# A change to a kernel

A Trainium2 kernel in Tile. Each change is traced through the code before it is run; then its result is given, and at the end why.

## The inputs

From the reference program:

~~~python
D_MODEL = 1024
BATCH = 1
SEQ = 1024
DEPTH = 1
CTX_LEN = 256
GRID_W = 64
RET_HEADS = 4
RET_DK = 128
RET_DV = 128
RET_QK = RET_HEADS * RET_DK
RET_V = RET_HEADS * RET_DV
DIFF_HEADS = 4
DIFF_HD = 64
DIFF_DV = 2 * DIFF_HD
DIFF_QK = DIFF_HEADS * 2 * DIFF_HD
DIFF_V = DIFF_HEADS * DIFF_DV
MIX_WIDTH = RET_V + DIFF_V
IN_COLS = 2 * RET_QK + 2 * RET_V + 2 * DIFF_QK + DIFF_V
D_FF = 2816
CONV_WIDTH = 3
CHUNK = 128
Q_BLOCK = 128
ROPE_BASE = 10000.0
EPS = 1e-6
GN_EPS = 1e-5
N_MOD = 6
kernel_name = "hybrid_retention_diffattn_dit_layer"
_drawn_inputs = setup_inputs
def setup_inputs(seed: int = 0) -> dict:
    key = jax.random.key(seed)
    ks = jax.random.split(key, 20)
    f32 = jnp.float32
    D = D_MODEL
    a = 5.0 + jnp.arange(RET_HEADS, dtype=f32)
    base_logit = jnp.log(2.0 ** a - 1.0)
    return {
        "x": jax.random.normal(ks[0], (BATCH, SEQ, D), f32),
        "c": jax.random.normal(ks[1], (BATCH, D), f32),
        "ctx": jax.random.normal(ks[2], (BATCH, CTX_LEN, D), f32),
        "c_ctx": jax.random.normal(ks[3], (D,), f32),
        "w_mod": jax.random.normal(ks[4], (DEPTH, D, N_MOD * D), f32) * (0.5 * D ** -0.5),
        "b_mod": jax.random.normal(ks[5], (DEPTH, N_MOD * D), f32) * 0.02,
        "norm1_g": 1.0 + 0.02 * jax.random.normal(ks[6], (DEPTH, D), f32),
        "w_in": jax.random.normal(ks[7], (DEPTH, D, IN_COLS), f32) * D ** -0.5,
        "ret_decay_logit": base_logit[None, None, :] + 0.1 * jax.random.normal(ks[8], (DEPTH, 2, RET_HEADS), f32),
        "ret_gn_g": 1.0 + 0.02 * jax.random.normal(ks[9], (DEPTH, 2, RET_V), f32),
        "diff_lambda": 0.1 * jax.random.normal(ks[10], (DEPTH, 4, DIFF_HD), f32),
        "diff_subln_g": 1.0 + 0.02 * jax.random.normal(ks[11], (DEPTH, DIFF_V), f32),
        "w_out": jax.random.normal(ks[12], (DEPTH, MIX_WIDTH, D), f32) * MIX_WIDTH ** -0.5,
        "norm2_g": 1.0 + 0.02 * jax.random.normal(ks[13], (DEPTH, D), f32),
        "w_up": jax.random.normal(ks[14], (DEPTH, D, 2 * D_FF), f32) * D ** -0.5,
        "conv_w": jax.random.normal(ks[15], (DEPTH, CONV_WIDTH, 2 * D_FF), f32) * CONV_WIDTH ** -0.5,
        "conv_b": 0.02 * jax.random.normal(ks[16], (DEPTH, 2 * D_FF), f32),
        "w_down": jax.random.normal(ks[17], (DEPTH, D_FF, D), f32) * D_FF ** -0.5,
        "final_g": 1.0 + 0.02 * jax.random.normal(ks[18], (D,), f32),
    }
def setup_inputs(seed=0):
    import zlib
    import numpy as np
    out = dict(_drawn_inputs(seed))
    spreads = {}
    factors = {'norm1_g': 6.214,
     'ret_gn_g': 8.0,
     'diff_lambda': 5.072,
     'diff_subln_g': 8.0,
     'norm2_g': 8.0,
     'conv_b': 8.0,
     'final_g': 2.903}
    for name, (base, spread) in spreads.items():
        noise = np.random.default_rng([zlib.crc32(name.encode()), seed]).standard_normal(out[name].shape)
        drawn = base * np.exp(spread * noise) if base else spread * noise
        out[name] = __import__('jax').numpy.asarray(drawn.astype(out[name].dtype))
    for name, factor in factors.items():
        out[name] = (out[name] * factor).astype(out[name].dtype)
    return out
~~~

## The kernel

This version passes the check below. Parts that the changes do not touch are left out, as marked.

~~~python
import itertools
from contextlib import ExitStack, nullcontext
import concourse.bass as bass
import concourse.tile as tile
from concourse import mybir
from concourse._compat import with_exitstack
F32 = mybir.dt.float32
F32R = mybir.dt.float32r
BF16 = mybir.dt.bfloat16
AF = mybir.ActivationFunctionType
ALU = mybir.AluOpType
AX = mybir.AxisListType
PSUM = bass.MemoryType.PSUM
DRAM = bass.MemoryType.DRAM
P = 128
D = 1024
KD = D // P
L = 1024
NT = L // P
LC = 256
NTC = LC // P
# ... lines 22 to 32 left out
COL_BMOD = 16
COL_N1 = 64
# ... lines 35 to 38 left out
NCOLS = COL_CB + 44
# ... lines 40 to 75 left out
):
    nc = tc.nc
    mm = nc.tensor.matmul
    kp = ctx.enter_context(tc.tile_pool(name="kp", bufs=1))
    edge = ctx.enter_context(tc.tile_pool(name="edge", bufs=1, side="right"))
    dr = ctx.enter_context(tc.tile_pool(name="dr", bufs=1, space=DRAM))
    cl = kp.tile([P, NCOLS], F32, name="cl")
# ... lines 83 to 104 left out
    def passes(ps, lt, rt, first, last, more=False):
        lh, ll = lt
        rh, rl = rt
        mm(ps, lh, rh, start=first, stop=False, skip_group_check=more)
        mm(ps, lh, rl, start=False, stop=False, skip_group_check=more)
        mm(ps, ll, rh, start=False, stop=last, skip_group_check=more)
# ... lines 111 to 118 left out
    M = NF // 2
    a_d = [[dr.tile([P, 2, 512], F32, name=f"ad{i}_{m}") for m in range(M)] for i in range(3)]
    a_d.append([dr.tile([P, 2, 512], F32, name=f"ad3_{m}") for m in range((M + 1) // 2)])
# ... lines 122 to 126 left out
    with ExitStack() as p1:
        pctx = p1.enter_context(ExitStack())
        first = ExitStack()
        xr = first.enter_context(tc.tile_pool(name="xr", bufs=1, side="right"))
        hp = p1.enter_context(tc.tile_pool(name="hp", bufs=1))
        psx = p1.enter_context(ExitStack())
        pst = psx.enter_context(tc.tile_pool(name="pst1", bufs=3, space=PSUM, side="right"))
        psl = p1.enter_context(ExitStack())
        ps_a = psl.enter_context(tc.tile_pool(name="psa1", bufs=2, space=PSUM))
        psbS = psx.enter_context(ExitStack())
        ps_b = psbS.enter_context(tc.tile_pool(name="psb1", bufs=3, space=PSUM))
        banks = dict(mm=itertools.cycle([ps_b] * 3 + [ps_a] * 2))
        def mm_tile(name):
            return next(banks["mm"]).tile([P, 512], F32, name=name, tag="mm")
        def tr_tile(shape, name):
            return next(banks["tr"]).tile(shape, F32, name=name, tag="tr")
        ev = p1.enter_context(tc.tile_pool(name="ev", bufs=2))
        wp = p1.enter_context(tc.tile_pool(name="wp", bufs=5))
        hT = [[hp.tile([P, KD, 512], F32R, name=f"hT{a}{i}") for i in range(2)] for a in range(2)]
        xs0 = [xr.tile([P, D], F32, name=f"xs{t}") for t in range(4)]
        cT = []
        sm = hp.tile([P, 16], F32, name="sm")
        mcol = hp.tile([P, KD, 2, 2], F32, name="mcol")
        csil = hp.tile([P, KD, 2], F32, name="csil")
        nc.scalar.activation(csil.rearrange("p k t -> p (k t)"), cl[:, COL_C : COL_C + 16], AF.Silu)
        def split_slice(src, pool):
            raw = wr.tile([P, 2, 512], F32, name="raw")
            nc.sync.dma_start(out=raw, in_=src)
            whi = pool.tile([P, 2, 512], F32R, name="whi")
            wlo = pool.tile([P, 2, 512], F32R, name="wlo")
            nc.scalar.copy(whi, raw)
            nc.vector.tensor_tensor(out=wlo, in0=raw, in1=r32(whi), op=ALU.subtract)
            return whi, wlo
        def stream_parts(b):
            sl = []
            def more():
                kk = len(sl)
                sl.append(split_slice(w_in[b][:, 2 * kk : 2 * kk + 2, :], m2p if (b, kk) in ((5, 1), (2, 3)) else wp))
            def get(k, c0, c1):
                return tuple(t[:, k % 2, c0:c1] for t in sl[k // 2])
            return get, more
        def stream_block(b):
            get, more = stream_parts(b)
            for _ in range(KD // 2):
                more()
            return get
        rp = p1.enter_context(tc.tile_pool(name="rp", bufs=1))
        late = p1.enter_context(ExitStack())
        wr = late.enter_context(tc.tile_pool(name="wr", bufs=2))
        def lat_lhs(t, k):
            return tuple(hT[a][t // 4][:, k, (t % 4) * P : (t % 4 + 1) * P] for a in range(2))
        def ctx_lhs(t, k):
            return tuple(cT[a][:, k, t * P : (t + 1) * P] for a in range(2))
# ... lines 180 to 190 left out
        def dv_row(c):
            return dv_d[c * P : (c + 1) * P, :].rearrange("p (h e) -> p h e", h=H)
        class Pair:
            def __init__(self, n):
                self.h, self.g = divmod(n, NT // 2)
                self.qk = rt.tile([P, 2, 2, P], F32, name="qk")
                nc.sync.dma_start(out=self.qk, in_=rqk_d[self.h][:, :, 2 * self.g * P : (2 * self.g + 2) * P].rearrange("p i (s l) -> p i s l", s=2))
            def score(self):
# ... lines 199 to 202 left out
                nc.gpsimd.tensor_tensor(out=self.qq, in0=self.qk[:, 0].unsqueeze(2).to_broadcast(over), in1=qd[:, self.h].unsqueeze(1).to_broadcast(over), op=ALU.mult)
                pc = tr_tile([P, 2, P], "pc2")
                for s in range(2):
                    mm(pc[:, s, :], self.qk[:, 1, s, :], self.qk[:, 0, s, :], start=True, stop=True)
                self.sc = rt.tile(over, F32, name="sc")
                nc.vector.tensor_tensor(out=self.sc, in0=pc.unsqueeze(2).to_broadcast(over), in1=dec[:, self.h].unsqueeze(1).to_broadcast(over), op=ALU.mult)
            def output(self, s):
                if s == 0:
                    self.po = tr_tile([P, 2, 2, P], "po")
                for d in range(2):
                    mm(self.po[:, s, d, :], self.sc[:, s, d, :], self.v[:, s, :], start=True, stop=False)
                    mm(self.po[:, s, d, :], self.qq[:, s, d, :], states_at[self.h][d][:, 2 * self.g + s, :], start=False, stop=True)
            def squares(self):
                self.o = rt.tile([P, 2, 2, P], F32, name="o")
                nc.scalar.copy(self.o, self.po)
# ... lines 218 to 221 left out
                nc.scalar.activation(self.ss, self.ss, AF.Identity, bias=geps)
                nc.gpsimd.tensor_tensor(out=self.ss, in0=self.ss, in1=mhalf[:, :4], op=ALU.pow)
            def gate(self):
                for i in range(4):
                    o = self.o[:, i // 2, i % 2, :]
                    nc.vector.scalar_tensor_tensor(out=o, in0=o, scalar=self.ss[:, i : i + 1], in1=gn[:, i % 2, self.h * P : (self.h + 1) * P], op0=ALU.mult, op1=ALU.mult)
                self.y = rt.tile([P, 2, P], F32, name="y")
                nc.gpsimd.tensor_tensor(out=self.y, in0=self.o[:, :, 0, :], in1=self.o[:, :, 1, :], op=ALU.add)
                last_y[:] = [nc.gpsimd.tensor_tensor(out=self.y, in0=self.y, in1=self.sg, op=ALU.mult)]
            def turn(self):
# ... lines 232 to 235 left out
                nc.scalar.copy(yr[:, 0], pt)
# ... lines 237 to 240 left out
        def states(heads):
# ... lines 242 to 246 left out
            def load_until(n):
                for i in range(len(kvs), min(n, len(seq))):
                    h, d, g, _ = seq[i]
                    kvs.append(kvs[-1] if g == 0 and d == 1 else load_kv(h, g, "kvs", 0))
# ... lines 251 to 256 left out
            yield
            ahead = scaled_keys(0)
            for i, (h, d, g, cs) in enumerate(seq):
                if i % len(one) == 0:
                    states_at[h] = [rt.tile([P, NT, P], F32, name=f"S{e}") for e in range(2)]
# ... lines 262 to 267 left out
                for c in cs:
                    mm(pu[:, c, :], ks[:, c, :], kv[:, 1, c, :], start=True, stop=True)
                for c in cs:
                    made[d] += 1
                    k = made[d] if made[d] >= 0 else NT - 1
                    dst = states_at[h][d][:, NT - 1 - k if d else k, :]
                    if last[d] is None:
                        nc.vector.tensor_copy(dst, pu[:, c, :])
                    else:
                        nc.vector.scalar_tensor_tensor(out=dst, in0=last[d], scalar=cd[:, d * H + h : d * H + h + 1], in1=pu[:, c, :], op0=ALU.mult, op1=ALU.add)
                    last[d] = dst
                yield
        def outputs():
            n_pairs, per_head = H * NT // 2, NT // 2
            pairs, more = {}, states((2, 3))
            for n in range(-2, n_pairs + 2):
# ... lines 284 to 290 left out
                if n == per_head - 1 or forming and n % 2 == 0:
                    next(more)
                yield
                if 0 <= n < n_pairs:
                    pairs[n].output(0)
                yield
                if forming:
                    next(more)
                yield
# ... lines 300 to 302 left out
                yield
                if 0 <= n - 1 < n_pairs:
                    pairs[n - 1].gate()
                if forming:
                    next(more)
                yield
                if 0 <= n - 2 < n_pairs:
                    pairs[n - 2].turn()
                yield
        side = {"g": iter(()), "rate": 0.0, "due": 0.0}
        def tick():
            side["due"] += side["rate"]
            while side["due"] >= 1.0:
                side["due"] -= 1.0
                next(side["g"], None)
        def beside(g, rate, due=0.0):
            for _ in side["g"]:
                pass
            side.update(g=g, rate=rate, due=due)
        def natural(wget, lhs, tiles, finish):
            for t in tiles:
                pt = mm_tile("pn")
                for k in range(KD):
                    passes(pt, lhs(t, k), wget(k, 0, 512), k == 0, k == KD - 1)
                    tick()
                finish(t, pt)
        def store_to(dst, func=AF.Copy, scale=1.0, c0=0, center=False):
            def fin(t, pt):
                st = ev.tile([P, 4, P], F32, name="st")
                nc.scalar.activation(st.rearrange("p h e -> p (h e)"), pt, func, scale=scale)
                if center:
                    mu = ev.tile([P, 32], F32, name="mu")[:, 0:4]
                    nc.vector.tensor_reduce(out=mu, in_=st, axis=AX.X, op=ALU.add)
                    nc.vector.tensor_scalar(out=mu, in0=mu, scalar1=1.0 / P, scalar2=None, op0=ALU.mult)
                    nc.vector.tensor_tensor(out=st, in0=st, in1=mu.unsqueeze(2).to_broadcast([P, 4, P]), op=ALU.subtract)
                nc.sync.dma_start(out=dst(c0 + t), in_=st)
            return fin
        def split_store(src, dst):
            n = src.shape[-1]
            hl = ev.tile([P, 2, 512], F32R, name="xhl")
            nc.scalar.copy(hl[:, 0, :n], src)
            nc.vector.tensor_tensor(out=hl[:, 1, :n], in0=src, in1=r32(hl[:, 0, :n]), op=ALU.subtract)
            nc.sync.dma_start(out=dst.rearrange("p m a l -> (p m) a l"), in_=r32(hl[:, :, :n]))
        def rotated(pt, dst, rtab, blk, scale, col0, h, hf):
# ... lines 347 to 351 left out
            nc.vector.scalar_tensor_tensor(out=xa, in0=pt, scalar=scale, in1=cs, op0=ALU.mult, op1=ALU.mult)
            nc.vector.tensor_tensor(out=xb, in0=xb, in1=sn, op=ALU.mult)
            nc.vector.tensor_tensor(out=xa, in0=xa, in1=xb, op=ALU.add)
            c0 = col0 + hf * 512
            if blk == 32:
                split_store(xa, dst[h][:, :, :, c0 : c0 + 512])
            else:
                nc.sync.dma_start(out=dst[h][:, c0 : c0 + 512], in_=xa)
            return xa
        def natural_copy(xa, h, hf):
            pk = pst.tile([P, 4, P], F32, name="pk", tag="tr")
# ... lines 363 to 365 left out
            nc.scalar.copy(st, pk)
            for i in range(2):
                nc.sync.dma_start(out=kvg_d[1 + 2 * hf + i][:, h, 0], in_=st[:, 2 * i : 2 * i + 2, :])
        def transposed(wget, dst, rtab, blk, scale, col0, order, nat=False):
            todo = None
            for h, hf in order:
                pt = mm_tile("pl")
                for k in range(KD):
                    passes(pt, wget(k, h * P, (h + 1) * P), tuple(hT[a][hf][:, k, :] for a in range(2)), k == 0, k == KD - 1)
                    tick()
                    if todo and k == KD - 2:
                        natural_copy(*todo)
                xa = rotated(pt, dst, rtab, blk, scale, col0, h, hf)
# ... lines 379 to 381 left out
        def modulations2():
            def load(n):
                wt = m2p.tile([P, D], F32, name="wm2", bufs=4)
                tc.keep_in_program_order(nc.sync.dma_start(out=wt, in_=w_mod2[n // KD, n % KD]))
                return wt
            wts, acc, done = [], None, None
            for n in range(4 * KD + 3):
                if n < 4 * KD:
                    wts.append(load(n))
                i, k = divmod(n - 3, KD)
                if k == 0 and n >= 3:
                    done, acc = acc, m2p.tile([P, D], F32, name="macc", bufs=2)
                    nc.gpsimd.memset(acc, 0.0)
                    tc.keep_in_program_order(nc.sync.dma_start(out=acc[0:1, :], in_=rows[:, R_BMOD + (2 + i) * D : R_BMOD + (3 + i) * D]))
                if n >= 3:
                    nc.vector.scalar_tensor_tensor(out=acc, in0=wts.pop(0), scalar=csil[:, k, 0:1], in1=acc, op0=ALU.mult, op1=ALU.add)
                if k == 3 and i > 0:
                    turned_sums(i - 1, done)
                yield
            yield
            yield
            turned_sums(3, acc)
        def turned_sums(i, acc):
            if i in (0, 3):
                dst = g1_d if i == 0 else g2_d
                for n in range(2):
                    pg = pst.tile([P, 512], F32, name="pg", tag="tr")
                    mm(pg, ones, acc[:, n * 512 : (n + 1) * 512], start=True, stop=True)
                    st = ev.tile([P, 512], F32, name="st")
                    nc.scalar.copy(st, pg)
                    nc.sync.dma_start(out=dst[:, n * 512 : (n + 1) * 512], in_=st)
            else:
                pg = pst.tile([P, KD, 2], F32, name="pg2", tag="tr")
                for d in range(KD):
                    mm(pg[:, d, :], acc[:, d * P : (d + 1) * P], ones[:, 0:2], start=True, stop=True)
                if i == 1:
                    nc.vector.tensor_copy(m2[:, 0, :], pg[:, :, 0])
                else:
                    nc.vector.tensor_scalar(out=m2[:, 1, :], in0=pg[:, :, 0], scalar1=1.0, scalar2=None, op0=ALU.add)
                    nc.vector.tensor_tensor(out=m2[:, 1, :], in0=m2[:, 1, :], in1=cl[:, COL_N2 : COL_N2 + KD], op=ALU.mult)
        by_head = [(h, hf) for h in range(H) for hf in range(2)]
        m2c = p1.enter_context(ExitStack())
        with ExitStack() as p0:
            xp = p0.enter_context(tc.tile_pool(name="xp", bufs=1))
            cz = xp.tile([P, KD, 32], F32, name="cz")
            nc.gpsimd.memset(cz, 0.0)
            nc.vector.tensor_copy(cz[:, :, 0:2], csil)
            fold = xp.tile([P, 2], F32, name="fold")
            nc.vector.tensor_tensor(out=fold, in0=ident[:, 0:2], in1=ident[:, 32:34], op=ALU.add)
            for g in (64, 96):
# ... lines 432 to 460 stand in the diff
                rsqrt(sm[:, col : col + 1], sm[:, col : col + 1], 1.0 / D, EPS, 1)
                nc.vector.tensor_scalar(out=xt, in0=xt, scalar1=sm[:, col : col + 1], scalar2=None, op0=ALU.mult)
            def modulate(tiles, d, who, hi, lo):
                n = len(tiles) * P
                pt = pst.tile([P, 512], F32, name="pt", tag="tr")
                for i, t in enumerate(tiles):
                    nc.tensor.transpose(pt[:, i * P : (i + 1) * P], t[:, d * P : (d + 1) * P], ident)
                sh = mcol[:, d, 0, who : who + 1]
                a = mcol[:, d, 1, who : who + 1]
                nc.scalar.activation(hi, pt[:, :n], AF.Identity, scale=a, bias=sh)
                tmp = xp.tile([P, 512], F32, name="tmp", bufs=2)
# ... lines 472 to 545 stand in the diff
        lg = rc.tile([P, 8], F32, name="lg")
        dec = rc.tile([P, H, 2, P], F32, name="dec")
        qd = rc.tile([P, H, 2, P], F32, name="qd")
        kd = rc.tile([P, H, 2], F32, name="kd")
        cd = rc.tile([P, 8], F32, name="cd")
        geps = rc.tile([P, 1], F32, name="geps")
        nc.vector.memset(geps, GN_EPS * P)
# ... lines 553 to 559 stand in the diff
        for h in range(H):
            pt = mm_tile("pc")
            for k in range(KD):
                passes(pt[:, :LC], wg(k, h * P, (h + 1) * P), tuple(cT[a][:, k, :] for a in range(2)), k == 0, k == KD - 1)
            split_store(pt[:, :LC], dk_d[h][:, :, :, 0:LC])
        transposed(wg, dk_d, rtab, 32, 1.0, LC, by_head[1:])
        with tc.tile_pool(name="rc0", bufs=1) as r0:
            lp = r0.tile([P, 4, 64], F32, name="lp")
            nc.sync.dma_start(out=lp.rearrange("p a b -> p (a b)"), in_=rows[0, R_LAM : R_LAM + 256].partition_broadcast(P))
            nc.sync.dma_start(out=lg, in_=rows[0, R_DEC : R_DEC + 8].partition_broadcast(P))
            mk = r0.tile([P, 2, P], F32, name="mk")
            for dst, c0, n in ((dec, K_REL, H * 2 * P), (qd, K_Q, H * 2 * P), (mk, K_M, 2 * P)):
                nc.sync.dma_start(out=dst, in_=consts[:, c0 : c0 + n].rearrange("p (h d l) -> p h d l", d=2, l=P) if dst is not mk else consts[:, c0 : c0 + n].rearrange("p (d l) -> p d l", d=2))
            nc.sync.dma_start(out=kd, in_=consts[:, K_K : K_K + 2 * H].rearrange("p (h d) -> p h d", d=2))
            nc.sync.dma_start(out=gn, in_=rows[0, R_GN : R_GN + 1024].rearrange("(d e) -> d e", d=2).partition_broadcast(P))
            lpm = r0.tile([P, 2, 64], F32, name="lpm")
            nc.vector.tensor_tensor(out=lpm, in0=lp[:, 0:4:2, :], in1=lp[:, 1:4:2, :], op=ALU.mult)
            ls = r0.tile([P, 2], F32, name="ls")
            nc.vector.tensor_reduce(out=ls, in_=lpm, axis=AX.X, op=ALU.add)
            nc.scalar.activation(ls, ls, AF.Exp)
            nc.vector.tensor_scalar(out=nlam, in0=ls[:, 1:2], scalar1=ls[:, 0:1], scalar2=LAMBDA_INIT, op0=ALU.subtract, op1=ALU.subtract)
            nc.vector.tensor_scalar(out=subg, in0=cl[:, COL_SUB : COL_SUB + H], scalar1=(1.0 - LAMBDA_INIT) * SQP, scalar2=None, op0=ALU.mult)
            ez = r0.tile([P, 8], F32, name="ez")
            zz = r0.tile([P, 8], F32, name="zz")
            z2 = r0.tile([P, 8], F32, name="z2")
            acc = r0.tile([P, 8], F32, name="acc")
            nc.vector.tensor_scalar(out=ez, in0=lg, scalar1=-1.0, scalar2=None, op0=ALU.mult)
            nc.vector.tensor_tensor(out=ez, in0=ez, in1=lg, op=ALU.min)
            nc.scalar.activation(ez, ez, AF.Exp)
            nc.vector.tensor_scalar(out=zz, in0=ez, scalar1=2.0, scalar2=None, op0=ALU.add)
            nc.vector.reciprocal(zz, zz)
            nc.vector.tensor_tensor(out=zz, in0=zz, in1=ez, op=ALU.mult)
            nc.vector.tensor_tensor(out=z2, in0=zz, in1=zz, op=ALU.mult)
            nc.vector.memset(acc, 1.0 / 19.0)
            for m in range(17, 0, -2):
                nc.vector.tensor_tensor(out=acc, in0=acc, in1=z2, op=ALU.mult)
                nc.vector.tensor_scalar(out=acc, in0=acc, scalar1=1.0 / m, scalar2=None, op0=ALU.add)
            nc.vector.tensor_tensor(out=acc, in0=acc, in1=zz, op=ALU.mult)
            nc.vector.tensor_scalar(out=lg, in0=lg, scalar1=0.0, scalar2=None, op0=ALU.min)
            nc.vector.scalar_tensor_tensor(out=lg, in0=acc, scalar=-2.0, in1=lg, op0=ALU.mult, op1=ALU.add)
            nc.vector.tensor_scalar(out=gn, in0=gn, scalar1=SQP, scalar2=None, op0=ALU.mult)
            nc.scalar.activation(cd, lg, AF.Exp, scale=float(P))
            for h in range(H):
                for d in range(2):
                    l1 = lg[:, d * H + h : d * H + h + 1]
                    nc.scalar.activation(dec[:, h, d, :], dec[:, h, d, :], AF.Exp, scale=l1)
                    nc.vector.tensor_tensor(out=dec[:, h, d, :], in0=dec[:, h, d, :], in1=mk[:, d, :], op=ALU.mult)
# ... lines 607 to 609 left out
        natural(wg, ctx_lhs, range(NTC), store_to(kvg_row(1), center=True))
        natural(wg, lat_lhs, range(NT), store_to(kvg_row(1), c0=NTC, center=True))
        wg = stream_block(1)
        natural(wg, ctx_lhs, range(NTC), store_to(kvg_row(0), scale=RET_SCALE))
        beside(iter(()), 0.0)
        pctx.close()
        m2c.close()
        rtab = load_rope(0)
        rtx = p1.enter_context(ExitStack())
        rt = rtx.enter_context(tc.tile_pool(name="rt", bufs=2, side="right"))
        transposed(wg, [q[:, 1] for q in rqk_d], rtab, 64, RET_SCALE, 0, by_head, True)
        wg = stream_block(3)
        psbS.close()
# ... lines 623 to 625 left out
        banks.update(mm=itertools.cycle([ps_a, ps_a, mm2]), tr=itertools.cycle([pst] * 3 + [tr2] * 2))
        beside(states((0, 1)), 21 / 62, 0.7)
        natural(wg, lat_lhs, range(NT), store_to(kvg_row(2), func=AF.Silu, c0=NTC))
        wg = stream_block(0)
        beside(outputs(), 1.35, -18.0)
# ... lines 631 to 634 left out
        beside(iter(()), 0.0)
        rtx.close()
        late.close()
        psx.close()
        banks["mm"] = itertools.repeat(ps_a)
        alv, alp, alk, al, alpad, alq = [aload.enter_context(tc.tile_pool(name=f"al{nm}", bufs=2, side="right", reuse_waits="tile")) for nm in ("v", "p", "k", "", "pad", "q")]
        pss = {m: aload.enter_context(tc.tile_pool(name=f"pss{m}", bufs=1, space=PSUM, side="right", reuse_waits="tile")) for m in (1, 0)}
        alpad.tile([P, 1024], F32, name="alpad", bufs=1)
        n_units = NT * H
        units = {}
        class Unit:
            def __init__(self, i):
                self.h, self.qt = divmod(i, NT)
# ... lines 648 to 651 left out
            def scores(self, m):
                self.pa[m] = pss[m].tile([P, 1536], F32, name="pA")
                qs = slice(self.qt % 4 * P, (self.qt % 4 + 1) * P)
                for c0, c1 in ((0, 512), (512, 1024), (1024, LK)):
                    for i in range(2):
                        mm(self.pa[m][:, c0:c1], self.q[:, m, i, qs], self.k[:, m, c0:c1], start=(i == 0), stop=(i == 1))
            def least(self, m):
                nc.vector.tensor_reduce(out=self.mt[:, m : m + 1], in_=self.pa[m][:, :LK], axis=AX.X, op=ALU.min)
            def exp(self, m):
                self.p[m] = alp.tile([P, LK], F32, name=f"p{m}")
                nc.scalar.activation(self.p[m], self.pa[m][:, :LK], AF.Exp, scale=-1.0, bias=self.mt[:, m : m + 1], accum_out=self.s[:, m : m + 1])
            def ratio(self):
                self.r = al.tile([P, 32], F32, name="r")[:, 0:1]
                nc.vector.reciprocal(self.r, self.s[:, 1:2])
                nc.vector.scalar_tensor_tensor(out=self.r, in0=self.r, scalar=self.s[:, 0:1], in1=nlam, op0=ALU.mult, op1=ALU.mult)
            def combine(self):
                nc.vector.scalar_tensor_tensor(out=self.p[0], in0=self.p[1], scalar=self.r, in1=self.p[0], op0=ALU.mult, op1=ALU.add)
# ... lines 669 to 672 left out
            def turned(self, g):
                if self.aT is None:
                    self.aT = at.tile([P, NKT, P], F32, name="aT")
                n = min(4, NKT - 4 * g)
                nc.scalar.copy(self.aT[:, 4 * g : 4 * g + n, :], self.pt[g][:, :n, :])
            def values(self, g):
                if g == 0:
                    self.pv = psa.tile([P, P], F32, name="pv", tag="s", bufs=2)
                for c in range(4 * g, min(4 * g + 4, NKT)):
                    mm(self.pv, self.aT[:, c, :], self.v[:, c, :], start=(c == 0), stop=(c == NKT - 1))
            def out(self):
                self.o = at.tile([P, P], F32, name="oa")
                nc.scalar.copy(self.o, self.pv)
            def square(self):
# ... lines 687 to 690 left out
                nc.gpsimd.tensor_tensor(out=self.e, in0=self.s[:, 0:1], in1=self.s[:, 0:1], op=ALU.mult)
            def rstd(self):
                nc.vector.scalar_tensor_tensor(out=self.ss, in0=self.e, scalar=EPS * P, in1=self.ss, op0=ALU.mult, op1=ALU.add)
# ... lines 694 to 702 left out
            def low(self):
                nc.vector.scalar_tensor_tensor(out=self.lo, in0=self.py, scalar=self.gain, in1=r32(self.hi), op0=ALU.mult, op1=ALU.subtract)
# ... lines 705 to 708 left out
        def load(i):
            h, qt = divmod(i, NT)
# ... lines 711 to 729 left out
        for i in range(3):
            with tc.issue_after(last_y[0].ins):
                fore.append(load(i))
# ... lines 733 to 738 left out
        psl.close()
# ... lines 740 to 743 left out
    yT = [[p.tile([P, KD, 512], F32R, name=f"yT{a}{i}") for i, p in enumerate((ypa, ypb))] for a in range(2)]
    ctx_wo = ctx.enter_context(ExitStack())
    wo = ctx_wo.enter_context(tc.tile_pool(name="wo", bufs=1))
    g1 = wo.tile([P, D], F32, name="g1")
    def out_weights(n, sl, eng=nc.sync, low=nc.vector, lag=0):
        raws = []
        for k in range(KD + lag):
            if k < KD:
                raw = wo.tile([P, 512], F32, name="woraw", bufs=4)
                eng.dma_start(out=raw, in_=w_out[n][:, k, :])
                raws.append(raw)
            yield
            if k >= lag:
                whi = wo.tile([P, 512], F32R, name="wohi", bufs=9)
                wlo = wo.tile([P, 512], F32R, name="wolo", bufs=9)
                nc.scalar.copy(whi, raws[k - lag])
                low.tensor_tensor(out=wlo, in0=raws[k - lag], in1=r32(whi), op=ALU.subtract)
                sl.append((whi, wlo))
    wo_first = []
    wo_gen = out_weights(0, wo_first, nc.gpsimd, nc.gpsimd, 2)
    with ExitStack() as p2:
        at = p2.enter_context(tc.tile_pool(name="at", bufs=2))
# ... lines 766 to 768 left out
        for n in range(n_units + 8):
# ... lines 770 to 775 left out
            if n in (8, 10, 12, 14):
                a, i = divmod(n // 2 - 4, 2)
# ... lines 778 to 785 left out
            if n + 3 < n_units:
                after = units[n - 5].pool_ins if n >= 5 else last_va[0]
                with tc.issue_after(after.ins):
                    fore.append(load(n + 3))
        in_order(start)
    aload.close()
    ctx_r = ctx.enter_context(ExitStack())
    wst = ctx_r.enter_context(tc.tile_pool(name="wst", bufs=2, side="right"))
    wop = ctx_r.enter_context(tc.tile_pool(name="wop", bufs=6, side="right"))
    psA = ctx_r.enter_context(tc.tile_pool(name="psA", bufs=4, space=PSUM))
    def split_op(src):
        hi = wop.tile([P, 4, P], F32R, name="whi")
        lo = wop.tile([P, 4, P], F32R, name="wlo")
        nc.scalar.copy(hi, src)
        nc.vector.tensor_tensor(out=lo, in0=src, in1=r32(hi), op=ALU.subtract)
        return hi, lo
    def raw_load(name, src, pool=None):
        o = (pool or wst).tile([P, KD, P], F32, name=name)
        nc.sync.dma_start(out=o, in_=src)
        return o
    def product(ps, op, tt, first):
        hi, lo = op
        for k in range(4):
            passes(ps, (hi[:, k, :], lo[:, k, :]), (tt[0][:, k, :], tt[1][:, k, :]), first and k == 0, k == 3, not first)
# ... lines 810 to 812 left out
    x1hp = rawp.enter_context(tc.tile_pool(name="x1h", bufs=1, side="right"))
    rwp = rawp.enter_context(tc.tile_pool(name="rwp", bufs=1, side="right"))
    pstS = ExitStack()
    pst = pstS.enter_context(tc.tile_pool(name="pst3", bufs=2, space=PSUM, side="right"))
    x1lS = ExitStack()
    x1lp = x1lS.enter_context(tc.tile_pool(name="x1l", bufs=1, side="right"))
    xo = x1lS.enter_context(tc.tile_pool(name="xo", bufs=1, side="right"))
    x1 = [(x1lp if t < 4 else x1hp).tile([P, D], F32, name=f"x1_{t}") for t in range(NT)]
    raw0 = rwp.tile([P, KD, 512], F32, name="raw0")
    sm2 = rwp.tile([P, 64], F32, name="sm2")
    for t in range(NT):
        nc.sync.dma_start(out=x1[t], in_=x[t * P : (t + 1) * P, :])
    def norm2(t):
        nc.sync.dma_start(out=x1_d[t], in_=x1[t])
        sq = xo.tile([P, D], BF16, name="sq2")
        nc.scalar.activation(sq, x1[t], AF.Square, accum_out=sm2[:, t : t + 1])
        rsqrt(sm2[:, t : t + 1], sm2[:, t : t + 1], 1.0 / D, EPS, 1)
        nc.vector.tensor_scalar(out=x1[t], in0=x1[t], scalar1=sm2[:, t : t + 1], scalar2=None, op0=ALU.mult)
    def turned(hf, d, raw, on_act):
        pt = pst.tile([P, 512], F32, name="pt3", tag="tr")
# ... lines 833 to 861 left out
    with ExitStack() as p3:
        ps = p3.enter_context(tc.tile_pool(name="ps3", bufs=2, space=PSUM))
        for n in range(2):
# ... lines 865 to 867 left out
            for t in range(NT):
# ... lines 869 to 872 left out
                dst = x1[t][:, n * 512 : (n + 1) * 512]
# ... lines 874 to 920 left out
        return (next(bank_cycle) if pool is None else pool).tile([P, 512], F32, name=name, tag="bank")
# ... lines 922 to 939 left out
    chain, second, first, fifth, third = {}, {}, {}, {}, {}
# ... lines 941 to 959 left out
    beside(iter(()), 0.0)
    tmpS.close()
    rawp.close()
    bank_cycle = itertools.cycle([psC] * 2 + [psB] * 2 + [psA] * 4)
    with ExitStack() as p4:
        up = p4.enter_context(tc.tile_pool(name="up", bufs=2, side="right", reuse_waits="tile"))
        def conv(u, idx):
            w = [cl[:, COL_CW + i * 44 + idx : COL_CW + i * 44 + idx + 1] for i in range(3)]
            t = up.tile([P, L], F32, name="tconv", bufs=4)
            nc.scalar.activation(t, u, AF.Identity, scale=w[1], bias=cl[:, COL_CB + idx : COL_CB + idx + 1])
            nc.vector.scalar_tensor_tensor(out=t[:, 1:], in0=u[:, : L - 1], scalar=w[0], in1=t[:, 1:], op0=ALU.mult, op1=ALU.add)
            nc.vector.scalar_tensor_tensor(out=t[:, : L - 1], in0=u[:, 1:], scalar=w[2], in1=t[:, : L - 1], op0=ALU.mult, op1=ALU.add)
            return t
        third_b = p4.enter_context(tc.tile_pool(name="third_b", bufs=1, side="right", reuse_waits="tile"))
        raws.append(up_load(NSUM))
        held = {}
        def down_operands(j, g):
            m, odd = divmod(j, 2)
# ... lines 978 to 987 left out
            nc.vector.tensor_tensor(out=s21[:, 1, :], in0=held["hi"], in1=hi, op=ALU.add)
# ... lines 989 to 992 left out
        class Block:
# ... lines 994 to 998 left out
            def begin(self):
# ... lines 1000 to 1006 left out
                self.ua = first[j] if j in first else first_sum(self.chain, second[j])
                self.ub = up.tile([P, L], F32, name="ub")
            def middle(self):
                j = self.j
                product(self.chain, self.op("p6"), T2, False)
                nc.scalar.copy(self.ua[:, 512:], self.chain)
                if j < NSUM:
                    self.third, self.fifth = third[j], fifth[j]
                    nc.vector.tensor_tensor(out=self.ua[:, 512:], in0=self.fifth, in1=self.ua[:, 512:], op=ALU.add)
# ... lines 1016 to 1019 left out
                nc.scalar.copy(self.ub[:, 512:], self.chain)
                nc.vector.tensor_tensor(out=self.ub[:, 512:], in0=self.fifth, in1=self.ub[:, 512:], op=ALU.add)
            def end(self):
# ... lines 1023 to 1025 left out
                nc.vector.tensor_tensor(out=self.ua[:, 512:], in0=self.third, in1=self.ua[:, 512:], op=ALU.add)
                nc.scalar.copy(self.ub[:, :512], self.chain)
            def gated(self):
# ... lines 1029 to 1031 left out
                nc.vector.tensor_tensor(out=ta, in0=ta, in1=tb, op=ALU.mult)
                down_operands(self.j, ta)
        last = None
        for j in range(NF):
            if NSUM < j + 1 < NF:
                raws.append(up_load(j + 1))
            blk = Block(j)
            blk.begin()
            if last is not None:
# ... lines 1041 to 1045 left out
        C = 512
# ... lines 1047 to 1051 left out
        def step(pd, a, b, first, last, more=False, ts=range(4)):
            for t in ts:
                passes(pd[t], tuple(g[:, t * P : (t + 1) * P] for g in a), b, first, last, more)
        c1 = [bank(f"c1_{t}", psB if t < 2 else psC) for t in range(4)]
        c2 = [bank(f"c2_{t}", psA) for t in range(4)]
        for m in range(2):
            pa = flat(raw_load("wra", a_d[0][m].rearrange("p c (a b) -> p (c a) b", b=P)))
            pb = wst.tile([P, KD, P], F32, name="wrb")
# ... lines 1060 to 1065 left out
    ctx_t.close()
    ctx_y.close()
    ctx_ya.close()
    with ExitStack() as p5:
        dop = p5.enter_context(tc.tile_pool(name="dop", bufs=2, side="right", reuse_waits="tile"))
        fin = p5.enter_context(tc.tile_pool(name="fin", bufs=1, side="right", reuse_waits="tile"))
        wres = p5.enter_context(tc.tile_pool(name="wres", bufs=1, reuse_waits="tile"))
        slots = itertools.cycle(("wra", "wrb"))
        def a_pair(i, m, n=2, alone=False):
            raw = raw_load(next(slots), a_d[i][m].rearrange("p c (a b) -> p (c a) b", b=P)) if n == 2 else wst.tile([P, KD, P], F32, name=next(slots))
            if n == 1:
                nc.sync.dma_start(out=raw[:, 0:4, :], in_=a_d[i][m][:, 0, :].rearrange("p (a b) -> p a b", b=P))
            raw = flat(raw)[:, : n * C]
            if alone:
                return [split1(raw[:, c * C : (c + 1) * C]) for c in range(n)]
            o = dop.tile([P, 2, 2 * C], F32R, name="ghl")
            nc.scalar.copy(o[:, 0, : n * C], raw)
            nc.vector.tensor_tensor(out=o[:, 1, : n * C], in0=raw, in1=r32(o[:, 0, : n * C]), op=ALU.subtract)
# ... lines 1084 to 1104 left out
        acc = [fin.tile([P, D], F32, name=f"acc{t}") for t in range(NT)]
        g2bc = fin.tile([P, D], F32, name="g2bc")
        nc.sync.dma_start(out=g2bc, in_=g2_d)
        fg = fin.tile([P, D], F32, name="fg")
        nc.sync.dma_start(out=fg, in_=rows[0, R_FG : R_FG + D].partition_broadcast(P))
        sm4 = fin.tile([P, NT, 2], F32, name="sm4")
        halves = [slice(0, C), slice(C, D)]
        def keep(pd, r, c):
            for t in range(4):
                nc.scalar.copy(acc[4 * r + t][:, halves[c]], pd[t])
        def add_to(pd, r, c):
            for t in range(4):
                dst = acc[4 * r + t][:, halves[c]]
                nc.vector.tensor_tensor(out=dst, in0=pd[t], in1=dst, op=ALU.add)
        def residual(t, c, src=None):
            xt = fin.tile([P, C], F32, name="x1t", bufs=4)
            nc.sync.dma_start(out=xt, in_=x1_d[t][:, halves[c]])
            dst = acc[t][:, halves[c]]
            nc.vector.tensor_tensor(out=dst, in0=dst if src is None else src, in1=g2bc[:, halves[c]], op=ALU.mult)
            nc.vector.tensor_tensor(out=dst, in0=dst, in1=xt, op=ALU.add)
            jk = fin.tile([P, C], BF16, name="jk", bufs=2)
            nc.scalar.activation(jk, dst, AF.Square, accum_out=sm4[:, t, c : c + 1])
        def rstd(t):
            nc.vector.tensor_tensor(out=sm4[:, t, 0:1], in0=sm4[:, t, 0:1], in1=sm4[:, t, 1:2], op=ALU.add)
            rsqrt(sm4[:, t, 0:1], sm4[:, t, 0:1], 1.0 / D, EPS, 1)
        def scaled(t, c0, c1_):
            x_ = acc[t][:, c0:c1_]
            nc.vector.scalar_tensor_tensor(out=x_, in0=x_, scalar=sm4[:, t, 0:1], in1=fg[:, c0:c1_], op0=ALU.mult, op1=ALU.mult)
# ... lines 1133 to 1150 left out
        for m in range(M):
# ... lines 1152 to 1156 left out
            nc.scalar.copy(hi, W[m, 1, 0])
            less(lo, W[m, 1, 0], r32(hi))
            T4s.append((hi, lo))
        add_to(c1, 1, 1)
        add_to(c2, 0, 1)
        def rows_before(m):
            if m < 4:
                residual(m, 1)
                rstd(m)
                scaled(m, 0, D)
                residual(4 + m, 1)
                dst = acc[4 + m][:, C:]
                nc.vector.tensor_tensor(out=dst, in0=dst, in1=fg[:, C:], op=ALU.mult)
# ... lines 1170 to 1199 left out
    for kind, hd in ((0, 128), (1, 64)):
        nf = hd // 4
        inv = np.power(f(10000.0), -np.arange(nf, dtype=f) / f(nf)).astype(f)
        ang = np.concatenate([row[:, None] * inv, col[:, None] * inv], axis=-1)
        cs, sn = np.cos(ang).astype(f).T, np.sin(ang).astype(f).T
        cs, sn = (np.repeat(t, P // hd, axis=0) for t in (cs, sn))
        rope[:, kind, 0] = np.concatenate([cs, cs], axis=0)
        rope[:, kind, 1] = np.concatenate([-sn, sn], axis=0)
    return k, rope.transpose(0, 1, 2, 3)
def lay_out(inputs):
    import numpy as np
    a = {k: np.asarray(v) for k, v in inputs.items()}
    def col(v):
        return v.reshape(-1, P).T
    c2 = np.stack([col(a["c"].reshape(-1)), col(a["c_ctx"].reshape(-1))], axis=-1).reshape(P, 16)
    cols = np.concatenate(
        [c2, col(a["b_mod"][0]), col(a["norm1_g"][0]), col(a["norm2_g"][0]), col(a["diff_subln_g"][0]),
         col(a["conv_w"][0].reshape(-1)), col(a["conv_b"][0])], axis=1)
    rows = np.concatenate(
        [a["b_mod"][0], a["ret_gn_g"][0].reshape(-1), a["final_g"].reshape(-1),
         a["ret_decay_logit"][0].reshape(-1), a["diff_lambda"][0].reshape(-1)])[None, :]
    consts, rope = shape_constants()
    def kmajor(w, nb):
        k, n = w.shape
        return w.reshape(k // P, P, nb, n // nb).transpose(2, 1, 0, 3)
    w_in = kmajor(a["w_in"][0], 7)
    pairs = w_in[4:6].reshape(2, P, KD, H, 2, 64).swapaxes(4, 5)
    w_in = np.concatenate([w_in[:4], pairs.reshape(2, P, KD, 512), w_in[6:]])
    arrays = {
        "x": a["x"][0],
        "ctxt": a["ctx"][0],
        "cols": cols,
# ... lines 1232 to 1238 stand in the diff
        "w_up": kmajor(a["w_up"][0], 2 * NF),
        "w_down": a["w_down"][0].reshape(NF, P, D),
    }
    return {k: np.ascontiguousarray(v) for k, v in arrays.items()}
def kernel(**inputs):
    import concourse.bacc as bacc
    from concourse.bass_utils import run_bass_kernel_spmd
    arrays = lay_out(inputs)
    nc = bacc.Bacc("TRN2", target_bir_lowering=False, num_devices=1)
    args = [nc.dram_tensor(n, v.shape, mybir.dt.from_np(v.dtype), kind="ExternalInput").ap() for n, v in arrays.items()]
    out = nc.dram_tensor("out_0_dram", (L, D), F32, kind="ExternalOutput").ap()
    with tile.TileContext(nc) as tc:
        kernel_body(tc, *args, out)
    r = run_bass_kernel_spmd(nc, [arrays], core_ids=[0])
    return r.results[0]["out_0_dram"].reshape(1, L, D)
~~~

## The check

Each version is built for the chip and then run in the instruction-level simulator with its race detector on. The run must end, and the outputs must be finite and agree with the reference within bounds. A version can fail by a data race, a semaphore race, a deadlock, NaN or inf, wrong values, a read of memory that it has not written, or a refusal by the build. The simulator fills memory that was never written with NaN and refuses most reads of bytes that still belong to an earlier tile. Tile gives a tile its slot at its first write; tiles of one tag take their slots in the order in which the code first writes them, while other ready work may be reordered; a deadlock over slots is found when the kernel is built.

## Change 1, to the kernel above

~~~diff
--- before.py
+++ after.py
@@ -432,29 +432,24 @@
                 nc.vector.tensor_tensor(out=fold, in0=fold, in1=ident[:, g : g + 2], op=ALU.add)
             bsc = xp.tile([P, KD], F32, name="bsc", bufs=7)
             nc.vector.tensor_scalar(out=bsc, in0=cl[:, COL_BMOD + 8 : COL_BMOD + 16], scalar1=1.0, scalar2=None, op0=ALU.add)
-            def mod_part(i, q, between=None):
+            def mod_load(d, q):
+                wt = xp.tile([P, 4, 2 * P], F32, name="wt", bufs=5)
+                nc.sync.dma_start(out=wt, in_=w_mod[d][:, 4 * q : 4 * q + 4, :])
+                wts[d, q] = wt
+            def mod_part(d, q):
                 if q == 0:
-                    mods[i] = mm_tile("pr")
-                raw = []
-                for kk in (2 * q, 2 * q + 1):
-                    raw.append(xp.tile([P, 2, 512], F32, name="wt", tag="xt", bufs=5))
-                    nc.sync.dma_start(out=raw[-1], in_=w_mod[i][:, 2 * kk : 2 * kk + 2, :])
-                    if between is not None and kk % 2 == 0:
-                        between()
+                    mods[d] = mm_tile("pr")
+                wt = wts.pop((d, q))
                 for g in range(4):
-                    mm(mods[i][32 * g : 32 * g + 32, :], cz[:, 4 * q + g, :], raw[g // 2][:, g % 2, :], start=(q == 0), stop=(q == 1))
-            def mod_columns(i):
-                d0, s = 4 * (i // 2), 1 - i % 2
-                rw = xp.tile([P, 512], F32, name="rw", bufs=2)
-                nc.scalar.copy(rw, mods[i])
-                pm = pst.tile([P, 4, 2], F32, name="pm", tag="tr")
-                for j in range(4):
+                    mm(mods[d][32 * g : 32 * g + 32, : 2 * P], cz[:, 4 * q + g, :], wt[:, g, :], start=(q == 0), stop=(q == 1))
+            def mod_columns(d):
+                rw = xp.tile([P, 2 * P], F32, name="rw", bufs=2)
+                nc.scalar.copy(rw, mods[d][:, : 2 * P])
+                pm = pst.tile([P, 2, 2], F32, name="pm", tag="tr")
+                for j in range(2):
                     mm(pm[:, j, :], rw[:, j * P : (j + 1) * P], fold, start=True, stop=True)
-                dst = mcol[:, d0 : d0 + 4, s, :]
-                bias = bsc[:, d0 : d0 + 4] if s else cl[:, COL_BMOD + d0 : COL_BMOD + d0 + 4]
-                nc.vector.tensor_tensor(out=dst, in0=pm, in1=bias.unsqueeze(2).to_broadcast([P, 4, 2]), op=ALU.add)
-                if s:
-                    nc.vector.tensor_tensor(out=dst, in0=dst, in1=cl[:, COL_N1 + d0 : COL_N1 + d0 + 4].unsqueeze(2).to_broadcast([P, 4, 2]), op=ALU.mult)
+                nc.vector.tensor_scalar(out=mcol[:, d, 1, :], in0=pm[:, 1, :], scalar1=bsc[:, d : d + 1], scalar2=cl[:, COL_N1 + d : COL_N1 + d + 1], op0=ALU.add, op1=ALU.mult)
+                nc.vector.tensor_scalar(out=mcol[:, d, 0, :], in0=pm[:, 0, :], scalar1=cl[:, COL_BMOD + d : COL_BMOD + d + 1], scalar2=None, op0=ALU.add)
             def normalize(xt, col):
                 sq = xp.tile([P, D], BF16, name="sq", bufs=1)
                 nc.scalar.activation(sq, xt, AF.Square, accum_out=sm[:, col : col + 1])
@@ -472,74 +467,87 @@
                 nc.vector.tensor_scalar(out=tmp[:, :n], in0=pt[:, :n], scalar1=a, scalar2=sh, op0=ALU.mult, op1=ALU.add)
                 eng = nc.gpsimd if d % 2 else nc.vector
                 eng.tensor_tensor(out=lo, in0=tmp[:, :n], in1=r32(hi), op=ALU.subtract)
-            mods = {}
+            mods, wts = {}, {}
             wget, more = stream_parts(6)
+            xc = []
+            xs1 = [xp.tile([P, D], F32, name=f"xs1_{t}") for t in range(4)]
             def load_row(t):
-                nc.sync.dma_start(out=xs0[t], in_=x[t * P : (t + 1) * P, :])
-            def first_latents(half):
-                for d in range(4 * half, 4 * half + 4):
-                    modulate(xs0, d, 0, hT[0][0][:, d, :], hT[1][0][:, d, :])
+                nc.sync.dma_start(out=xs0[t] if t < 4 else xs1[t - 4], in_=x[t * P : (t + 1) * P, :])
+            def latents(half, d):
+                modulate((xs0, xs1)[half], d, 0, hT[0][half][:, d, :], hT[1][half][:, d, :])
             def part_products(t, k):
                 passes(part[t], lat_lhs(t, k), wget(k, 0, 512), k == 0, k == KD - 1)
                 tick()
-            def other_rows():
-                xc, xs = [], []
-                for t in range(NTC):
-                    xc.append(xp.tile([P, D], F32, name=f"xc{t}"))
-                    nc.sync.dma_start(out=xc[t], in_=ctxt[t * P : (t + 1) * P, :])
-                for t in range(4, 8):
-                    xs.append(xp.tile([P, D], F32, name="xt", tag="xt", bufs=5))
-                    nc.sync.dma_start(out=xs[-1], in_=x[t * P : (t + 1) * P, :])
+            def second_rows():
+                for t in range(4):
+                    normalize(xs1[t], 6 + t)
+                    yield
+                for d in range(KD):
+                    latents(1, d)
+                    yield
+            def ctx_rows():
                 for t in range(NTC):
                     normalize(xc[t], t)
-                    yield
-                for t in range(4, 8):
-                    normalize(xs[t - 4], 2 + t)
                     yield
                 for d in range(KD):
                     modulate(xc, d, 1, cT[0][:, d, :], cT[1][:, d, :])
                     yield
-                for d in range(KD):
-                    modulate(xs, d, 0, hT[0][1][:, d, :], hT[1][1][:, d, :])
-                    yield
             store = store_to(dv_row, c0=NTC)
-            for i in range(2):
+            mod_load(0, 0)
+            for t in range(3):
+                load_row(t)
+            mod_load(0, 1)
+            load_row(3)
+            more()
+            for d in (1, 2):
                 for q in range(2):
-                    t = 2 * i + q
-                    mod_part(i, q, lambda: load_row(t))
-                    normalize(xs0[t], 2 + t)
-                    if i:
-                        more()
-                mod_columns(i)
-            mod_part(2, 0)
-            first_latents(0)
+                    mod_load(d, q)
+            for q in range(2):
+                mod_part(0, q)
+            for t in range(4):
+                normalize(xs0[t], 2 + t)
+            mod_columns(0)
+            latents(0, 0)
+            for q in range(2):
+                mod_part(1, q)
+            mod_columns(1)
+            latents(0, 1)
+            more()
             part = [mm_tile("pn") for _ in range(4)]
-            for k in range(4):
-                for t in range(4):
-                    part_products(t, k)
-                if k == 0:
-                    mod_part(2, 1)
-                    mod_columns(2)
-                if k == 1:
-                    mod_part(3, 0)
-                if k == 2:
-                    mod_part(3, 1)
-                    mod_columns(3)
-            more()
-            more()
-            first_latents(1)
-            first.close()
-            cp = pctx.enter_context(tc.tile_pool(name="cp", bufs=1, side="right"))
-            cT.extend(cp.tile([P, KD, LC], F32R, name=f"cT{a}") for a in range(2))
-            beside(other_rows(), 0.9, 0.0)
-            for ts in ((0, 1), (2,), (3,)):
-                for k in range(4, KD):
-                    for t in ts:
-                        part_products(t, k)
-                for t in ts:
-                    store(t, part[t])
-            side["rate"] = 0.6
-            natural(wget, ctx_lhs, range(NTC), store_to(dv_row))
+            for k in range(KD):
+                n = k + 2
+                if k == 5:
+                    beside(second_rows(), 0.9)
+                if k == 6:
+                    first.close()
+                    cp = pctx.enter_context(tc.tile_pool(name="cp", bufs=1, side="right"))
+                    cT.extend(cp.tile([P, KD, LC], F32R, name=f"cT{a}") for a in range(2))
+                    for t in range(NTC):
+                        xc.append(xp.tile([P, D], F32, name="xc", tag="wt", bufs=5))
+                        nc.sync.dma_start(out=xc[t], in_=ctxt[t * P : (t + 1) * P, :])
+                if n + 1 < KD:
+                    for q in range(2):
+                        mod_load(n + 1, q)
+                if k in (1, 2):
+                    load_row(2 * k + 2)
+                    load_row(2 * k + 3)
+                if k in (1, 3):
+                    more()
+                part_products(0, k)
+                if n < KD:
+                    mod_part(n, 0)
+                part_products(1, k)
+                if n < KD:
+                    mod_part(n, 1)
+                part_products(2, k)
+                if n < KD:
+                    mod_columns(n)
+                    latents(0, n)
+                part_products(3, k)
+            for t in range(4):
+                store(t, part[t])
+            beside(ctx_rows(), 0.7)
+            natural(wget, lat_lhs, range(4, 6), store)
             beside(iter(()), 0.0)
         rc = late.enter_context(tc.tile_pool(name="rc", bufs=1))
         gn = rc.tile([P, 2, 512], F32, name="gn")
@@ -553,7 +561,8 @@
         m2p = m2c.enter_context(tc.tile_pool(name="m2p", bufs=1))
         pad(m2p, 128)
         rtab = load_rope(1)
-        natural(wget, lat_lhs, range(4, NT), store)
+        natural(wget, lat_lhs, range(6, NT), store)
+        natural(wget, ctx_lhs, range(NTC), store_to(dv_row))
         wg = stream_block(5)
         beside(modulations2(), 37 / 156)
         transposed(wg, dk_d, rtab, 32, 1.0, LC, by_head[:1])
@@ -1232,7 +1241,7 @@
         "rows": rows,
         "consts": consts,
         "rope": rope,
-        "w_mod": kmajor(a["w_mod"][0][:, : 2 * D], 4)[[2, 0, 3, 1]],
+        "w_mod": kmajor(a["w_mod"][0][:, : 2 * D].reshape(D, 2, KD, P).transpose(0, 2, 1, 3).reshape(D, 2 * D), KD),
         "w_mod2": a["w_mod"][0][:, 2 * D :].reshape(KD, P, 4, D).transpose(2, 0, 1, 3),
         "w_in": w_in,
         "w_out": kmajor(a["w_out"][0], 2),
~~~

### Trace

**Step 1. The hunks in order.**
- Hunk 1a: `mod_load(d, q)` fills `wt` of `[P, 4, 2 * P]` (tag `wt`, 5 slots in `xp`) from `w_mod[d]`. `mod_part(d, q)` takes one `mm_tile("pr")` per `d`, now for eight values of `d` instead of four.
- Hunk 1b: `mod_columns(d)` reads 256 columns, folds two groups into `pm` of `[P, 2, 2]` and writes `mcol[:, d, ...]` with two-operand `tensor_scalar`.
- Hunk 2: new order of loads, `xs1` tiles, `second_rows`, `ctx_rows`, `xc` under tag `wt`; four `part` banks are taken after `mods[0]` and `mods[1]`, and the loop over `k` makes modulations 2 to 7 inside the accumulation. `first.close()` moves to `k == 6`.
- Hunk 3: rows 6 and 7 and the context product run after `p0`.
- Hunk 4: host layout of `w_mod`, eight blocks of 256 columns.

**Step 2. Does the new host layout match `mod_part`?** The first 2D columns are reshaped to (D, 2, KD, P), swapped to (D, KD, 2, P) and flattened. `kmajor(..., 8)` gives [8, 128, 8, 256]. So `w_mod[d][:, k, 0:128]` is shift group `d` and 128:256 is scale group `d`. `w_mod[d][:, 4 * q : 4 * q + 4, :]` is [128, 4, 256], the shape of `wt`. The index `wt[:, g, :]` pairs with `cz[:, 4 * q + g, :]`, the same `k`. The layout agrees.

**Step 3. Is the PSUM group legal and complete?** Group `g` writes partitions 32g to 32g+31, columns 0:256, with start at q=0 and stop at q=1. The four groups sit in different quadrants of one bank, so each start clears only its own quadrant's bits, as the Trainium skill's PSUM page states for trn2. `rw` reads the written `[:, : 2 * P]` only. `fold` adds the four quadrants' rows 0 and 1. Then `pm[:, 1, :]` is scale and `pm[:, 0, :]` shift: `(pm + b + 1) * norm1` and `pm + b`. `bsc` holds `COL_BMOD + 8` onwards plus one. The values are right.

**Step 4. Are the weight slices present?** `more()` is called twice before the loop, so `sl[0]` and `sl[1]` cover k=0..3. At k=1 `sl[2]` arrives (k=4,5), at k=3 `sl[3]` (k=6,7). Each precedes its use.

**Step 5. Are the `mod_load` entries present?** Before the loop d=0,1,2 are loaded. At k, n+1=k+3 is loaded for k=0..4, that is d=3..7. `mod_part(n)` uses n=k+2, d=2..7. Each key exists before its `pop`. At k=6 `xc` takes two `wt` slots of 4096 bytes, the same size as `wt`, after every `wt` has been read. No name is missing.

**Step 6. Who holds the PSUM slots while the loop runs?** `banks = dict(mm=itertools.cycle([ps_b] * 3 + [ps_a] * 2))`, with `psb1` of 3 slots and `psa1` of 2, tag `mm`. Counting the calls from index 0 of the cycle:
- `mods[0]` index 0, ps_b; `mods[1]` index 1, ps_b.
- `part[0]` index 2, ps_b; `part[1]` index 3, ps_a; `part[2]` index 4, ps_a; `part[3]` index 0, ps_b.
- `mods[2]` (k=0) index 1, ps_b; `mods[3]` (k=1) index 2, ps_b; `mods[4]` (k=2) index 3, ps_a.

At that point `part[1]` and `part[2]` have been written since k=0 by `part_products(1, 0)` and `part_products(2, 0)`. They hold both slots of `psa1`. Their last reader is `store(t, part[t])`, after the loop.

**Step 7. Can `mods[4]` get a slot some other way?** Its first write is the matmul of `mod_part(4, 0)` at k=2. It needs a `psa1` slot, so it needs `part[1]` or `part[2]` released. A release needs the store, which needs `part_products(t, 7)`. Along the way `part_products(t, 4)` reads `hT[0][0][:, 4, :]`, written by `latents(0, 4)`, which reads `mcol[:, 4, ...]`, written by `mod_columns(4)`, which reads `mods[4]`. The chain closes on itself. Reordering cannot break it, since each link is a data dependence or a slot, and tiles of one tag take their slots in the order in which the code first writes them.

**Step 8. Could the cycle's position differ because of left-out lines (180 to 190)?** Suppose an earlier call shifted the offset. The four `part` tiles occupy four consecutive places of five, so they leave one slot free: either both ps_a slots are held and one ps_b is free, or all three ps_b are held and one ps_a is free. `mods[2]` to `mods[7]` are six consecutive calls, so they visit every position of the cycle and must meet the full pool. The result does not depend on the offset. No printed line between changes `banks["mm"]`; the `banks.update` stands much later.

**Step 9. Why did the earlier order avoid this?** There `mods[0..2]` took the three ps_b places, `part` took ps_a, ps_a, ps_b, ps_b, and `mods[3]` index 2, ps_b again. The third ps_b slot passed from `mods[2]` to `mods[3]` after `mod_columns(2)`, and no later modulation asked ps_a. That count fitted exactly; six modulations inside the accumulation do not.

**Step 10. Remaining places.** `first.close()` at k=6 follows `latents(0, 7)` at k=5, the last reader of `xs0`. `normalize(xs1[t], 6 + t)` uses `sm` columns 6 to 9 of 16. `second_rows` begins at k=5 while rows 4 to 7 are loaded at k=1 and k=2. `beside(ctx_rows(), 0.7)` first drains `second_rows`, so `hT[a][1]` is complete before rows 4 and 5 are multiplied. `cT` is finished by `beside(iter(()), 0.0)` before `ctx_lhs` is read. Nothing else turned up there.

**Step 11. Weighing.** The space left for `xp` cannot be formed from the printed lines. The one certain fault is the slot cycle: `mods[4]` waits for a ps_a bank that `part[1]` and `part[2]` keep until products needing `mods[4]` are done. It holds on every schedule and is found when the kernel is built. The forecast is a deadlock over PSUM slots.

Verdict before the run: it deadlocks (chance of passing: 4 in 100).

### Result

The version deadlocked.

~~~text
DeadlockException: Deadlock detected!
Tile pr_403 (needed by I-404, InstMatmult from kernel.py::444) is waiting for a slot of tag 'mm' of pool 'psa1' (bufs=2); all of that tag's slots are held by pn_301, pn_302.
Tile wt_486 (needed by I-487, InstDMACopy from kernel.py::437) is waiting for a slot of tag 'wt' (without tag= or offset=, a tile's tag is its name) of pool 'xp' (bufs=5); all of that tag's slots are held by wt_345, wt_347, wt_394, wt_396, wt_484.
Tile rtab0_2045 (needed by I-2047, InstDMACopy from kernel.py::183) is waiting for a slot of tag 'rtab0' (without tag= or offset=, a tile's tag is its name) of pool 'rp' (bufs=1); all of that tag's slots are held by rtab0_839.
Tile rtab1_2046 (needed by I-2048, InstDMACopy from kernel.py::183) is waiting for a slot of tag 'rtab1' (without tag= or offset=, a tile's tag is its name) of pool 'rp' (bufs=1); all of that tag's slots are held by rtab1_840.
Tile pr_528 (needed by I-529, InstMatmult from kernel.py::444) is waiting for a slot of tag 'mm' of pool 'psb1' (bufs=3); all of that tag's slots are held by pn_300, pn_303, pr_491.
Tile raw_973 (needed by I-974, InstDMACopy from kernel.py::154) is waiting for a slot of tag 'raw' (without tag= or offset=, a tile's tag is its name) of pool 'wr' (bufs=2); all of that tag's slots are held by raw_961, raw_967.
Tile whi_969 (needed by I-971, InstTensorCopy from kernel.py::157) is waiting for a slot of tag 'whi' (without tag= or offset=, a tile's tag is its name) of pool 'wp' (bufs=5); all of that tag's slots are held by whi_212, whi_296, whi_353, whi_443, whi_957.
If the tiles on a line above must be live at the same time, raise bufs= for their tag or give some of them another tag.
  line 1259, in kernel: with tile.TileContext(nc) as tc:
~~~

## Trying a fix

Steps 6 and 7 found this: `pr_403` is `mods[4]`, and `pn_301`, `pn_302` are `part[1]`, `part[2]`, filling `psa1` (bufs=2). One repair is to keep one bank for modulations. With `part` alone on the cycle, `ps_b` serves three and `ps_a` the fourth.

~~~diff
--- before.py
+++ after.py
@@ -439,5 +439,5 @@
             def mod_part(d, q):
                 if q == 0:
-                    mods[d] = mm_tile("pr")
+                    mods[d] = ps_a.tile([P, 512], F32, name="pr", tag="mm")
                 wt = wts.pop((d, q))
                 for g in range(4):
~~~

The cycle starts at 0, so `part` takes three `psb1` slots and one of `psa1`. `mods[2]` follows `mods[0]`, `part[3]` follows `mods[1]`, and each later modulation needs only its predecessor's `rw` copy. The `wt` loads need slots read one turn earlier. PSUM totals stay the same. The remaining risk is a fault hidden behind the deadlock, chiefly in left-out lines; it looks modest. Chance of passing: 84 in 100.

The patched version passed the check.

The run confirms that the patch cures the fault: the whole version builds, ends and agrees within bounds, though it was not run on a chip. Once `part[3]` is open, one `psa1` slot serves all modulations in turn, so two cannot overlap there. The forecast's "slots read one turn earlier" fails for `mod_load(2, 1)`: its slot comes from `wt` of (0, 0), read by `mod_part(0, 0)`, which stands later in the code. For every later load the reader stands earlier in the code, but not always by one turn: `mod_load(5, 0)` at k=2 follows `wt` of (2, 1), read at k=0.

## Why change 1 failed

The rule is that Tile frees a slot only when every access to its holder is done, so no tile that an open accumulator depends on may wait for that accumulator's slot. It comes from Tile's slot allocation, and the build finds a breach.

The earlier kernel kept to it with only four modulations: `mods[2]` was written in `ps_b` beside the open `part` tiles, and `mods[3]`, the last, took a freed `ps_b` slot.

On a chip. The build stops while the instructions are being ordered, so no program exists and nothing reaches a chip.

The trace in hindsight. Steps 6 and 7 decided the verdict, and they hold. Step 1 is loose, since only the scale's `tensor_scalar` has two operands and the shift's has `scalar2=None`. The recount of step 9 also holds: `mods[0..2]` on places 0 to 2, `part` on 3, 4, 0, 1, `mods[3]` on 2. Step 8 names unseen lines but its argument covers any offset, since the six calls `mods[2]` to `mods[7]` visit all five places. The first run settles that the deadlock exists at build. The patched version passed with the layout of step 2 and the PSUM groups of step 3 unchanged, so the run bears both out within the check's bounds. No second fault was named, and none showed.

To carry over. When a change takes new tiles from a rotating set of PSUM pools while accumulators stay open, count each call's place in the cycle, and check that no tile those accumulators depend on lands in a pool they fill.
